# A change to a kernel

A Trainium2 kernel in raw Bass. Each change is traced through the code before it is run; then its result is given, and at the end why.

## The inputs

From the reference program:

~~~python
D_MODEL = 1024
BATCH = 1
SEQ = 512
DEPTH = 2
CHUNK = 64
Q_BLOCK = 128
N_MIXERS = 3
D_FF = 2816
EPS = 1e-6
A_HEADS = 8
A_KV_HEADS = 2
A_GROUP = A_HEADS // A_KV_HEADS
A_HEAD_DIM = 128
IDX_HEADS = 8
IDX_DIM = 64
TOPK_MAX = 256
A_SIZES = (A_HEADS * A_HEAD_DIM, A_KV_HEADS * A_HEAD_DIM, A_KV_HEADS * A_HEAD_DIM, IDX_HEADS * IDX_DIM, IDX_DIM, IDX_HEADS)
B_HEADS = 8
B_HEAD_DIM = 128
B_SIZES = (B_HEADS * B_HEAD_DIM, B_HEADS * B_HEAD_DIM, B_HEADS * B_HEAD_DIM, B_HEADS, B_HEADS * B_HEAD_DIM)
C_HEADS = 4
C_KEY_DIM = D_MODEL // 2
C_VAL_DIM = D_MODEL
C_HK = C_KEY_DIM // C_HEADS
C_HV = C_VAL_DIM // C_HEADS
C_GATE_RANK = 16
C_GATE_TAU = 16.0
C_SIZES = (C_KEY_DIM, C_KEY_DIM, C_VAL_DIM, C_VAL_DIM, C_GATE_RANK)
N_A = len(range(0, DEPTH, N_MIXERS))
N_B = len(range(1, DEPTH, N_MIXERS))
N_C = len(range(2, DEPTH, N_MIXERS))
kernel_name = "hybrid_dsa_fox_gla_macaron_adaln"
_drawn_inputs = setup_inputs
def setup_inputs(seed: int = 0) -> dict:
    key = jax.random.key(seed)
    ks = jax.random.split(key, 24)
    nrm = lambda k, shape, s: jax.random.normal(k, shape, jnp.float32) * s
    D = D_MODEL
    return {
        "x": nrm(ks[0], (BATCH, SEQ, D), 1.0),
        "c": nrm(ks[1], (BATCH, D), 1.0),
        "mod_w": nrm(ks[2], (DEPTH, D, 9 * D), 0.5 * D ** -0.5),
        "mod_b": nrm(ks[3], (DEPTH, 9 * D), 0.02),
        "ffn1_w_gu": nrm(ks[4], (DEPTH, D, 2 * D_FF), D ** -0.5),
        "ffn1_w_down": nrm(ks[5], (DEPTH, D_FF, D), D_FF ** -0.5),
        "ffn2_w_gu": nrm(ks[6], (DEPTH, D, 2 * D_FF), D ** -0.5),
        "ffn2_w_down": nrm(ks[7], (DEPTH, D_FF, D), D_FF ** -0.5),
        "post_gain": 1.0 + nrm(ks[8], (DEPTH, D), 0.02),
        "dsa_w_in": nrm(ks[9], (N_A, D, sum(A_SIZES)), D ** -0.5),
        "dsa_q_gain": 1.0 + nrm(ks[10], (N_A, A_HEAD_DIM), 0.02),
        "dsa_k_gain": 1.0 + nrm(ks[11], (N_A, A_HEAD_DIM), 0.02),
        "dsa_w_out": nrm(ks[12], (N_A, A_HEADS * A_HEAD_DIM, D), (A_HEADS * A_HEAD_DIM) ** -0.5),
        "fox_w_in": nrm(ks[13], (N_B, D, sum(B_SIZES)), D ** -0.5),
        "fox_f_bias": jax.random.uniform(ks[14], (N_B, B_HEADS), jnp.float32, 1.0, 4.0),
        "fox_q_gain": 1.0 + nrm(ks[15], (N_B, B_HEAD_DIM), 0.02),
        "fox_k_gain": 1.0 + nrm(ks[16], (N_B, B_HEAD_DIM), 0.02),
        "fox_w_out": nrm(ks[17], (N_B, B_HEADS * B_HEAD_DIM, D), (B_HEADS * B_HEAD_DIM) ** -0.5),
        "gla_w_in": nrm(ks[18], (N_C, D, sum(C_SIZES)), D ** -0.5),
        "gla_w_gate_up": nrm(ks[19], (N_C, C_GATE_RANK, C_KEY_DIM), C_GATE_RANK ** -0.5),
        "gla_b_gate": nrm(ks[20], (N_C, C_KEY_DIM), 0.1),
        "gla_o_gain": 1.0 + nrm(ks[21], (N_C, C_HV), 0.02),
        "gla_w_out": nrm(ks[22], (N_C, C_VAL_DIM, D), C_VAL_DIM ** -0.5),
    }
def setup_inputs(seed=0):
    import zlib
    import numpy as np
    out = dict(_drawn_inputs(seed))
    spreads = {}
    factors = {'dsa_q_gain': 8.0, 'dsa_k_gain': 8.0, 'fox_q_gain': 21.596, 'fox_k_gain': 8.0}
    for name, (base, spread) in spreads.items():
        noise = np.random.default_rng([zlib.crc32(name.encode()), seed]).standard_normal(out[name].shape)
        drawn = base * np.exp(spread * noise) if base else spread * noise
        out[name] = __import__('jax').numpy.asarray(drawn.astype(out[name].dtype))
    for name, factor in factors.items():
        out[name] = (out[name] * factor).astype(out[name].dtype)
    return out
~~~

## The kernel

This version passes the check below. Parts that the changes do not touch are left out, as marked.

~~~python
from contextlib import ExitStack
import concourse.bass as bass
from concourse import mybir
from concourse.alu_op_type import AluOpType as ALU
F32 = mybir.dt.float32
F32R = mybir.dt.float32r
BF16 = mybir.dt.bfloat16
ACT = mybir.ActivationFunctionType
P = 128
D = 1024
SEQ = 512
KT = D // P
NB = SEQ // P
# ... lines 14 to 16 left out
EPS = 1e-6
HEADS = 8
# ... lines 19 to 28 left out
TAKEN = -3e38
RING = 4
MODC = 512
MOD_COLS = 9 * D // P
# ... lines 33 to 38 stand in the diff
FFN_UNITS = 2 * FF_TILES + 3 * KT
DSA_UNITS = 5 + 2 * KV_HEADS + HEADS + KT
FOX_UNITS = 1 + 4 * HEADS + KT
FFN_BASE = [0, FFN_UNITS + DSA_UNITS, 2 * FFN_UNITS + DSA_UNITS, 3 * FFN_UNITS + DSA_UNITS + FOX_UNITS]
# ... lines 43 to 58 left out
def build(nc, x, c, mod_w, mod_b, ffn1_w_gu, ffn1_w_down, ffn2_w_gu, ffn2_w_down, post_gain,
# ... lines 60 to 62 left out
    with ctx:
        def sb(name, shape, dt=F32):
            return ctx.enter_context(nc.sbuf_tensor(name, shape, dt))
        def sem(name):
            return ctx.enter_context(nc.semaphore(name))
# ... lines 68 to 70 left out
        xT = sb("xT", [P, KT, SEQ])
        h_hi = sb("h_hi", [P, KT, SEQ], F32R)
        h_lo = sb("h_lo", [P, KT, SEQ], F32R)
        hid_hi = sb("hid_hi", [P, KT, SEQ], F32R)
        hid_lo = sb("hid_lo", [P, KT, SEQ], F32R)
        mod_raw = sb("mod_raw", [P, 2, 2, MODC])
        mod_acc = sb("mod_acc", [P, MODC])
        act_tmp = sb("act_tmp", [P, 2, SEQ])
        dve_tmp = sb("dve_tmp", [P, 2, SEQ])
# ... lines 80 to 85 stand in the diff
        ones = sb("ones", [P, P])
        minus_half = sb("minus_half", [P, NB * HEADS])
        modb = sb("modb", [P, 2 * MOD_COLS])
        modc = sb("modc", [P, 2 * MOD_COLS])
        cols = sb("cols", [P, 28])
        cond = sb("cond", [P, KT])
        scale1 = sb("scale1", [P, KT])
# ... lines 93 to 95 left out
        var = sb("var", [P, 2, NB * HEADS])
        rstd = sb("rstd", [P, 2, NB * HEADS])
# ... lines 98 to 104 left out
        qk = sb("qk", [P, 4, SEQ], F32R)
# ... lines 106 to 111 left out
        def piece(at, n):
            return arena[:, at:at + n]
        x_in = piece(0, NB * D).rearrange("p (b n) -> p b n", b=NB)
        rows = piece(4096, 128)
        modb_rows = piece(4224, 256).rearrange("p (l n) -> p l n", l=2)
        y_out = piece(0, NB * D).rearrange("p (b n) -> p b n", b=NB)
        mod_row = [ssum[0:1, :], sq[0:1, 0, :]]
        first_acc = [mod_acc, piece(4480, MODC)]
# ... lines 120 to 122 left out
        x_slot = [tiles_of(piece(2 * MODC * s, 2 * MODC)) for s in range(NB)]
        raw_slot = [mod_raw[:, s, :, :] for s in range(2)]
        spare_slot = tiles_of(piece(4992, 2 * MODC))
        mod_slots = (raw_slot + [wraw_slot[2], wraw_slot[3]]
                     + [wraw_slot[0], wraw_slot[1], act_tmp[:, :, :], spare_slot]
                     + [dve_tmp[:, :, :]] + x_slot
                     + [raw_slot[1], act_tmp[:, :, :], spare_slot])
        mask = piece(0, KEYS)
        iq = piece(1280, 4 * SEQ).rearrange("p (t n) -> p t n", t=4)
        relu = piece(3328, 2 * SEQ).rearrange("p (t n) -> p t n", t=2)
        ikx = piece(4352, SEQ)
        ikd = piece(4864, SEQ)
# ... lines 135 to 140 stand in the diff
        fox_nb = piece(2560, 2 * SEQ).rearrange("p (t n) -> p t n", t=2)
        fox_S = [piece(3584, KEYS), piece(4864, KEYS)]
        cum = piece(4864, SEQ)
        cum_hi, cum_lo = hid_hi[0:HEADS, KT - 1, :], hid_lo[0:HEADS, KT - 1, :]
        bank = [ctx.enter_context(nc.psum_tensor(f"bank{i}", [P, SEQ], F32)) for i in range(8)]
        S_BANK, T_BANK, KV_BANK, STAT, RB, MODB, OB, VB = (4, 5), (6, 2), (2, 3), 3, 6, 5, 7, 4
        K_BANK = (2, 6)
        raw_in = [sem(f"raw_in{s}") for s in range(RING)]
        hi_ready, lo_ready, unit_done, evicted = sem("hi_ready"), sem("lo_ready"), sem("unit_done"), sem("evicted")
        x_load, small_load, const_ready, bf_ready = sem("x_load"), sem("small_load"), sem("const_ready"), sem("bf_ready")
        rows_turned, cols_ready, cond_ready = sem("rows_turned"), sem("cols_ready"), sem("cond_ready")
# ... lines 152 to 159 stand in the diff
        normed, h_rounded, h_ready = sem("normed"), sem("h_rounded"), sem("h_ready")
        act_out, hid_rounded, hid_ready = sem("act_out"), sem("hid_rounded"), sem("hid_ready")
        posted = sem("posted")
        linked = sem("linked")
        ik_spread, iw_turned, dots_done, relu_ready, relu_used = (
            sem("ik_spread"), sem("iw_turned"), sem("dots_done"), sem("relu_ready"), sem("relu_used"))
        qk_sq, qk_stat, k_rb, k_ready = sem("qk_sq"), sem("qk_stat"), sem("k_rb"), sem("k_ready")
        v_turned, v_rounded, v_ready = sem("v_turned"), sem("v_rounded"), sem("v_ready")
        q_rounded, qk_normed, qk_rounded = sem("q_rounded"), sem("qk_normed"), sem("qk_rounded")
        s_done, masked, negmax_ready, exp_done, p_ready = (
            sem("s_done"), sem("masked"), sem("negmax_ready"), sem("exp_done"), sem("p_ready"))
        p_turned, pt_rounded, pt_ready = sem("p_turned"), sem("pt_rounded"), sem("pt_ready")
# ... lines 172 to 177 stand in the diff
        def dn(f):
            return (ffn1_w_down, ffn2_w_down)[f % 2][f // 2]
        def blocks(w, r0, k, c0, n):
            return w[r0:r0 + k * P, bass.ds(c0, n)].rearrange("(k p) n -> p k n", p=P)
# ... lines 182 to 192 left out
        def _(sp):
# ... lines 194 to 220 left out
            for f in range(16):
# ... lines 222 to 225 left out
                if f == 14:
                    sp.wait_ge(mod_direct, 1)
# ... lines 228 to 244 left out
        def _(pool):
            pool.memset(ident[:, :], 0.0).then_inc(const_ready, 1)
            pool.memset(causal[:, :], 0.0).then_inc(const_ready, 1)
            pool.memset(ones[:, :], 1.0).then_inc(const_ready, 1)
# ... lines 249 to 254 left out
            def fill(c0, i, q):
                layer, col = c0 // MOD_CHUNKS, (c0 % MOD_CHUNKS) * MODC + i * MODC
                if 4 * c0 + q >= 18:
                    pool.wait_ge(mod_step, 2 * (4 * (c0 - PE_CHUNKS) + q - 1) + i * 8)
                pool.dma_start(mod_raw[:, q % 2, :, :], blocks(mod_w[layer], 2 * q * P, 2, col, MODC))\
# ... lines 260 to 263 left out
                        fill(c0, i, q)
            def job(j, n, at=0):
                pool.wait_ge(var_ready, j + 1)
                pool.tensor_tensor(rstd[:, j % 2, at:at + n], var[:, j % 2, at:at + n], minus_half[:, 0:n], ALU.pow)\
# ... lines 268 to 274 stand in the diff
            job(1, 4)
            pool.wait_ge(evicted, DSA_BASE + 5)
            pool.dma_start(ikd[64:128, :], ikx[0:64, :]).then_inc(ik_spread, 16)
            pool.dma_start(act_tmp[0:8, 0, :], ikx[64:72, :]).then_inc(ik_spread, 16)
            job(2, 8)
            def lo(n):
                pool.wait_ge(hi_ready, n + 1)
                pool.tensor_tensor(wlo[:, n % RING, :, :], wraw[:, n % RING, :, :],
                                   whi[:, n % RING, :, :].bitcast(F32), ALU.subtract).then_inc(lo_ready, 1)
            pool.wait_ge(lo_ready, DSA_BASE + 12)
            for j in range(HEADS):
                if j == HEADS - 1:
                    job(3, NB * EARLY)
                lo(DSA_BASE + 12 + j)
# ... lines 289 to 294 left out
            chunks(28, 36)
            job(8, 4)
            for j in range(HEADS):
                job(9 + j, 8)
# ... lines 299 to 304 stand in the diff
            def hi(s, i=0):
                if s >= UNITS:
                    return
                act.wait_ge(raw_in[s % RING], 16 * (s // RING + 1) + 16 * i)
                if s >= RING:
                    act.wait_ge(unit_done, s - RING + 1 + RING * i)
                act.activation(whi[:, s % RING, :, :], wraw[:, s % RING, :, :], ACT.Copy).then_inc(hi_ready, 1)
# ... lines 312 to 322 stand in the diff
                for k in range(KT):
                    act.wait_ge(normed, KT * v + k + 1)
                    act.activation(h_hi[:, k, :], dve_tmp[:, k % 2, :], ACT.Identity, bias=modc[:, sh + k:sh + k + 1],
                                   scale=1.0).then_inc(h_rounded, 1)
            def ffn(f, st):
                for t, (f0, k) in enumerate(THIRDS):
                    up, down = third_units(f, t)
                    def up_body(up, i, h0):
                        for q in range(2):
# ... lines 332 to 339 left out
                            act.activation(hid_hi[:, bass.ds(i * 2 + h0 + q, 1), :], dve_tmp[:, q:q + 1, :], ACT.Copy)\
# ... lines 341 to 347 left out
                            up_body(up, i, 0)
                    if t < 2:
                        with act.Fori(0, 2) as i:
                            for q in range(4):
# ... lines 352 to 361 stand in the diff
                slot = J % len(S)
                sb_ = S[slot][:, BOFF[b]:BOFF[b] + (b + 1) * P]
                act.activation(sb_, sb_, ACT.Exp, bias=negmax[:, slot, b:b + 1], scale=1.0,
                               accum_out=rowsum[:, slot, b:b + 1]).then_inc(exp_done, 1)
# ... lines 366 to 371 left out
            act.dma_start(rows[0:8, :], c[0, :].rearrange("(k p) -> k p", p=P)).then_inc(c_load, 16)
            act.wait_ge(c_turned, 1)
            act.activation(cond[:, :], bank[RB][:, 0:KT], ACT.Silu).then_inc(cond_ready, 1)
# ... lines 375 to 381 left out
            for k in range(KT):
                act.wait_ge(xt_done, k + 1)
                act.activation(xT[:, k, :], bank[k % 4][:, :], ACT.Copy).then_inc(xt_copied, 1)
            for k in range(KT):
                act.wait_ge(xt_copied, k + 1)
                square(0, k)
            act.wait_ge(stat_done, 1)
            for r in range(PE_CHUNKS):
                act.wait_ge(mod_direct, r + 1)
                act.activation(mod_row[r], bank[r][0:1, :], ACT.Copy).then_inc(row_ready, 1)
# ... lines 392 to 404 left out
            for g in range(KV_HEADS):
                act.wait_ge(unit_done, U + 6 + g)
                act.activation(sq[:, g, :], bank[(U + 5 + g) % 2][:, :], ACT.Square).then_inc(qk_sq, 1)
# ... lines 408 to 425 left out
            for j in range(HEADS):
# ... lines 427 to 429 left out
                act.activation(sq[:, j % 2, :], bank[n % 2][:, :], ACT.Square).then_inc(qk_sq, 1)
                act.activation(hid_hi[:, j, :], bank[n % 2][:, :], ACT.Copy, scale=cols[:, 24:25]).then_inc(q_rounded, 1)
# ... lines 432 to 436 left out
            for j in range(HEADS + 3):
# ... lines 438 to 441 left out
                        exps(j - 1, dsa_S, b)
                if j >= 3:
                    act.wait_ge(pv_done, j - 2)
                    act.activation(hid_hi[:, j - 3, :], bank[OB][:, :], ACT.Copy).then_inc(hid_rounded, 1)
# ... lines 446 to 454 stand in the diff
            U = FOX_BASE
            act.wait_ge(unit_done, U + 1)
            hi(U + 4)
            act.wait_ge(fz_ready, 1)
            z_small = dve_tmp[0:HEADS, 1, :]
            act.activation(z_small, z_small, ACT.Exp).then_inc(ls_ready, 1)
            act.wait_ge(ls_ready, 1)
            act.activation(z_small, z_small, ACT.Ln, bias=ones[0:HEADS, 0:1], scale=1.0).then_inc(ls_ready, 1)
            def fox_units(j):
                n = U + 1 + 4 * j
                for q in range(2):
# ... lines 466 to 468 left out
                    act.activation(act_tmp[:, q, :], bank[(n + q) % 2][:, :], ACT.Square).then_inc(qk_sq, 1)
                    hi(n + q + 4)
                act.wait_ge(nb_done, j + 1)
                act.activation(fox_nb[:, j % 2, :], bank[OB][:, :], ACT.Copy).then_inc(nb_ready, 1)
# ... lines 473 to 485 left out
            for j in range(HEADS + 1):
# ... lines 487 to 493 left out
                if j:
                    act.wait_ge(gated, j)
                    act.activation(hid_hi[:, j - 1, :], dve_tmp[:, 1, :], ACT.Copy).then_inc(hid_rounded, 1)
# ... lines 497 to 506 left out
        def _(dve):
            links = [0]
            def link(ins):
                links[0] += 1
                ins.then_inc(linked, 1)
                dve.wait_ge(linked, links[0])
            def lo(s, i=0):
                if s >= UNITS:
                    return
                dve.wait_ge(hi_ready, s + 1 + RING * i)
                dve.tensor_tensor(wlo[:, s % RING, :, :], wraw[:, s % RING, :, :], whi[:, s % RING, :, :].bitcast(F32),
                                  ALU.subtract).then_inc(lo_ready, 1)
            def mod_add(acc, src, k, done):
                if k == 0:
                    ins = dve.tensor_scalar(acc, src, cond[:, 0:1], None, ALU.mult)
                else:
                    dve.wait_ge(mod_step, done)
                    ins = dve.scalar_tensor_tensor(out=acc, in0=src, scalar=cond[:, k:k + 1], in1=acc, op0=ALU.mult,
                                                   op1=ALU.add)
# ... lines 526 to 538 left out
                    mod_add(first_acc[ch][:, 0:MODC], mod_slots[f][:, k % 2, :], k, 8 * ch + k)
            def mod_keep(c0, i):
                dve.wait_ge(mod_summed, c0 + 1 + i)
                dve.tensor_tensor(modc[:, bass.ds(4 * c0 + i * 4, 4)], bank[MODB][:, 0:4],
# ... lines 543 to 551 stand in the diff
                link(dve.tensor_copy(root[:, j % 2, 0, 0:n], rstd[:, j % 2, 0:n]))
                dve.tensor_tensor(root[:, j % 2, 1, 0:n], rstd[:, j % 2, 0:n], root[:, j % 2, 0, 0:n].bitcast(F32),
# ... lines 554 to 569 stand in the diff
                    dve.scalar_tensor_tensor(out=h_lo[:, k, :], in0=dve_tmp[:, k % 2, :],
                                             scalar=modc[:, base + k:base + k + 1],
                                             in1=h_hi[:, k, :].bitcast(F32), op0=ALU.add, op1=ALU.subtract)\
                        .then_inc(h_ready, 1)
# ... lines 574 to 580 stand in the diff
                lower(KT - 1)
            def make_gate(layer, which):
                base = MOD_COLS * layer + 3 * KT * which + 2 * KT
                dve.wait_ge(mod_kept, (base + KT) // 4)
                link(dve.tensor_scalar(gate[:, :], modc[:, base:base + KT], 0.5, None, ALU.mult))
            def add_x(s, d, i, g):
                dve.wait_ge(unit_done, s + 1 + 4 * i)
                dve.scalar_tensor_tensor(out=xT[:, bass.ds(i * 4 + d, 1), :], in0=bank[s % 4][:, :].unsqueeze(1),
                                         scalar=g[:, bass.ds(i * 4 + d, 1)], in1=xT[:, bass.ds(i * 4 + d, 1), :],
                                         op0=ALU.mult, op1=ALU.add).then_inc(evicted, 1)
# ... lines 591 to 596 stand in the diff
                plan = mod_plan(f)
                for t, (f0, k) in enumerate(THIRDS):
                    up, down = third_units(f, t)
                    tile0 = HID_BASE[("ffn", f)] + f0
                    pair0 = PAIR_BASE[f] + f0
                    mod_up, mod_down = plan.get(("up", t)), plan.get(("down", t))
                    def up_body(i):
                        for q in range(2):
# ... lines 605 to 608 left out
                            dve.tensor_tensor(dve_tmp[:, q, :], act_tmp[:, q, :], bank[(s + 1) % 4][:, :], ALU.mult)\
                                .then_inc(evicted, 2)
                            lo(s + 4, i)
                            dve.wait_ge(hid_rounded, tile0 + q + 1 + 2 * i)
                            dve.tensor_tensor(hid_lo[:, bass.ds(i * 2 + q, 1), :], dve_tmp[:, q:q + 1, :],
                                              hid_hi[:, bass.ds(i * 2 + q, 1), :].bitcast(F32), ALU.subtract)\
                                .then_inc(hid_ready, 1)
                            lo(s + 5, i)
# ... lines 617 to 622 left out
                    if t < 2:
                        with dve.Fori(0, 2) as i:
                            for q in range(4):
# ... lines 626 to 628 left out
                                lo(down + q + 4, i)
                            if mod_down is not None:
                                mod_keep(mod_down, i)
                    else:
                        down_stats(down, st, gate)
            def post(st, layer):
                spread_rstd(st)
                for d in range(KT):
                    at = 8 + KT * layer + d
                    dve.scalar_tensor_tensor(out=xT[:, d, :], in0=xT[:, d, :], scalar=cols[:, at:at + 1],
                                             in1=bank[RB][:, :], op0=ALU.mult, op1=ALU.mult).then_inc(posted, 1)
            def mask_rows(J, S, b, bias, scale):
# ... lines 641 to 644 left out
                dve.tensor_tensor_reduce(out=S[slot][:, BOFF[b]:BOFF[b] + w], in0=bank[S_BANK[b % 2]][:, 0:w],
                                         in1=bias, scale=scale, scalar=-3e38, op0=ALU.add, op1=ALU.max,
                                         accum_out=rowmax[:, slot, b:b + 1]).then_inc(masked, 1)
            def negate_max(J, S):
                slot = J % len(S)
                dve.wait_ge(masked, NB * (J + 1))
                dve.tensor_scalar(negmax[:, slot, :], rowmax[:, slot, :], -1.0, None, ALU.mult)\
                    .then_inc(negmax_ready, 1)
            def invert_sums(J, S):
                slot = J % len(S)
                dve.wait_ge(exp_done, NB * (J + 1))
                link(dve.reciprocal(rowinv[:, slot, :], rowsum[:, slot, :]))
            def normalise(J, S, b):
                slot = J % len(S)
                sb_ = S[slot][:, BOFF[b]:BOFF[b] + (b + 1) * P]
                dve.tensor_scalar(sb_, sb_, rowinv[:, slot, b:b + 1], None, ALU.mult).then_inc(p_ready, 1)
# ... lines 661 to 674 left out
            for d in range(KT):
                add_sq(0, d)
            first_ops(1)
            spread_rstd(0)
            dve.wait_ge(rows_turned, 1)
            dve.tensor_copy(modb[:, :], bank[4][:, 32:32 + 2 * MOD_COLS])
            dve.tensor_copy(cols[:, :], bank[4][:, 0:28]).then_inc(cols_ready, 1)
# ... lines 682 to 703 stand in the diff
            ffn(0, 1)
            norm(1, 1, 0, 1)
            U = DSA_BASE
            for n in range(4):
                dve.wait_ge(unit_done, U + max(n + 1, 2))
                dve.tensor_copy(iq[:, n, :], bank[(U + n) % 2][:, :]).then_inc(evicted, 1)
                lo(U + 4 + n)
            dve.wait_ge(unit_done, U + 5)
            dve.tensor_copy(ikx[0:72, :], bank[(U + 4) % 2][0:72, :]).then_inc(evicted, 1)
            for g in range(KV_HEADS):
                dve.wait_ge(qk_sq, g + 1)
                dve.tensor_scalar(dsa_k[:, g, :], bank[(U + 5 + g) % 2][:, :], kgain[:, 0:1], None, ALU.mult)\
                    .then_inc(evicted, 1)
                lo(U + 8 + g)
            dve.wait_ge(iw_turned, 1)
            link(dve.tensor_scalar(iw[:, :], bank[T_BANK[0]][:, 0:NB * 8], float(IDX_HEADS * IDX_DIM) ** -0.5, None,
                                   ALU.mult))
            for m in range(3 * IDX_HEADS):
# ... lines 722 to 725 left out
                if head == 0:
                    ins = dve.tensor_scalar(sc, relu[:, m % 2, 0:w], iw[:, at:at + 1], None, ALU.mult)
                else:
                    dve.wait_ge(relu_used, m)
                    ins = dve.scalar_tensor_tensor(out=sc, in0=relu[:, m % 2, 0:w], scalar=iw[:, at:at + 1], in1=sc,
                                                   op0=ALU.mult, op1=ALU.add)
                ins.then_inc(relu_used, 1)
            lo(U + 10)
            link(dve.memset(mask[:, 0:P], 0.0))
            link(dve.memset(mask[0:CHUNK, P - CHUNK:P], MASKED))
            dve.wait_ge(qk_stat, 1)
            dve.tensor_scalar(var[:, 0, 0:8], bank[STAT][:, 0:8], 1.0, HD * EPS, ALU.mult, ALU.add)\
                .then_inc(var_ready, 1)
            def top_k(b, r0, r1):
                w = (b + 1) * P
                sc = mask[:, BOFF[b]:BOFF[b] + w]
                if r0 == 0:
                    link(dve.memset(mask[0:CHUNK, BOFF[b] + w - CHUNK:BOFF[b] + w], OUTSIDE))
                for r in range(r0, r1):
                    link(dve.max(top8[:, :], sc))
                    link(dve.match_replace(out=sc, in_to_replace=top8[:, :], in_values=sc, imm_value=TAKEN))
                if r1 == TOPK // 8:
                    link(dve.tensor_scalar(sc, sc, (TAKEN + OUTSIDE) / 2, MASKED, ALU.is_gt, ALU.mult))
            top_k(1, 0, 4)
            split_roots(2, 2 * NB)
            for g in range(KV_HEADS):
                dve.wait_ge(k_rb, g + 1)
                dve.tensor_tensor(dsa_k[:, g, :], dsa_k[:, g, :], bank[K_BANK[g]][:, :], ALU.mult)\
# ... lines 754 to 758 left out
            lo(U + 11)
            pieces = [(1, 4, 10), (1, 10, 16), (2, 0, 5), (2, 5, 10), (2, 10, 16), (3, 0, 4), (3, 4, 8), (3, 8, 12)]
            for j in range(HEADS):
                if j == EARLY + 1:
                    dve.wait_ge(qk_stat, 1 + EARLY)
                    dve.tensor_scalar(var[:, 1, 0:NB * EARLY], bank[STAT][:, 0:NB * EARLY], 1.0, HD * EPS, ALU.mult,
                                      ALU.add).then_inc(var_ready, 1)
# ... lines 766 to 768 left out
                dve.scalar_tensor_tensor(out=hid_lo[:, j, :], in0=bank[n % 2][:, :], scalar=cols[:, 24:25],
                                         in1=hid_hi[:, j, :].bitcast(F32), op0=ALU.mult, op1=ALU.subtract)\
# ... lines 771 to 773 left out
            dve.tensor_scalar(var[:, 0, NB * EARLY:], bank[STAT][:, NB * EARLY:NB * HEADS], 1.0, HD * EPS, ALU.mult,
                              ALU.add).then_inc(var_ready, 1)
            top_k(3, 14, 16)
            dve.wait_ge(rstd_ready, 4)
            for j in range(HEADS + 3):
                if j == EARLY:
                    dve.wait_ge(rstd_ready, 5)
# ... lines 781 to 784 left out
                for b in range(NB):
                    if j >= 3 and b < NB - 1:
                        split_pt(j - 3, b + 1)
                    if j < HEADS:
                        at = NB * j + b
                        mask_rows(j, dsa_S, b, mask[:, BOFF[b]:BOFF[b] + (b + 1) * P],
                                  rstd[:, int(j < EARLY), at:at + 1])
# ... lines 792 to 795 left out
                if j == 1:
# ... lines 797 to 799 left out
                    lo(U + 20)
                if j >= 3:
                    dve.wait_ge(hid_rounded, HID_BASE["dsa"] + j - 2)
                    dve.tensor_tensor(hid_lo[:, j - 3, :], bank[OB][:, :], hid_hi[:, j - 3, :].bitcast(F32),
                                      ALU.subtract).then_inc(hid_ready, 1)
# ... lines 805 to 814 stand in the diff
            z, z_small = dve_tmp[0:HEADS, 0, :], dve_tmp[0:HEADS, 1, :]
            dve.wait_ge(unit_done, U + 1)
            dve.memset(sq[0:HEADS, 0, :], 1.0)
            dve.tensor_scalar(z, bank[U % 2][0:HEADS, :], f_bias[:, 0:1], None, ALU.add).then_inc(evicted, 1)
            dve.wait_ge(evicted, U + 1)
            dve.scalar_tensor_tensor(out=z_small, in0=z, scalar=-1.0, in1=z, op0=ALU.mult, op1=ALU.min)\
                .then_inc(fz_ready, 1)
            lo(U + 4)
            dve.wait_ge(ls_ready, 2)
            link(dve.scalar_tensor_tensor(out=z, in0=z, scalar=0.0, in1=z_small, op0=ALU.min, op1=ALU.subtract))
            link(dve.tensor_tensor_scan(cum[0:HEADS, :], sq[0:HEADS, 0, :], z, 0.0, ALU.mult, ALU.subtract))
            link(dve.tensor_copy(cum_hi, cum[0:HEADS, :]))
            dve.tensor_tensor(cum_lo, cum[0:HEADS, :], cum_hi.bitcast(F32), ALU.subtract).then_inc(cum_ready, 1)
            def fox_units(j):
                n = U + 1 + 4 * j
                for q, g in enumerate((cols[:, 26:27], kgain[:, 1:2])):
# ... lines 831 to 833 left out
                    dve.tensor_scalar(fox_qk[:, q, :], bank[(n + q) % 2][:, :], g, None, ALU.mult).then_inc(evicted, 1)
                    lo(n + q + 4)
                dve.wait_ge(qk_stat, 10 + j)
                dve.tensor_scalar(var[:, (9 + j) % 2, 0:8], bank[STAT][:, 0:8], 1.0, HD * EPS, ALU.mult, ALU.add)\
                    .then_inc(var_ready, 1)
                split_roots(9 + j, 2 * NB)
                for q in range(2):
                    dve.wait_ge(k_rb, 3 + 2 * j + q)
                    dve.tensor_tensor(fox_qk[:, q, :], fox_qk[:, q, :], bank[KV_BANK[q]][:, :], ALU.mult)\
# ... lines 843 to 848 left out
                lo(n + 6)
                if j == 0:
                    lo(n + 7)
            fox_units(0)
            for j in range(HEADS + 1):
# ... lines 854 to 865 left out
                if 1 <= j < HEADS:
                    lo(U + 1 + 4 * j + 7)
                if j:
                    dve.wait_ge(pv_done, J)
                    dve.wait_ge(hid_ready, HID_BASE["fox"] + j - 1)
                    dve.tensor_tensor(dve_tmp[:, 1, :], bank[OB][:, :], fox_sig[:, (j - 1) % 2, :], ALU.mult)\
                        .then_inc(gated, 1)
                    dve.wait_ge(hid_rounded, HID_BASE["fox"] + j)
                    dve.tensor_tensor(hid_lo[:, j - 1, :], dve_tmp[:, 1, :], hid_hi[:, j - 1, :].bitcast(F32),
# ... lines 875 to 882 left out
            norm(5, 6, 1, 2)
            ffn(3, 7)
            post(7, 1)
# ... lines 886 to 890 left out
        def _(pe):
            def three(dst, s, k, hi_, lo_, first, last):
                w = s % RING
                pe.matmul(dst, whi[:, w, k, :], hi_, start=first, stop=False)
                pe.matmul(dst, whi[:, w, k, :], lo_, start=False, stop=False)
                return pe.matmul(dst, wlo[:, w, k, :], hi_, start=False, stop=last)
            def unit(s, i, dst, K, A_hi, A_lo, free, ready=None):
# ... lines 898 to 900 left out
                for k in range(K):
                    if ready is not None:
                        pe.wait_ge(hid_ready, ready + k + 1)
                    ins = three(dst, s, k, A_hi[:, k, :], A_lo[:, k, :], k == 0, k == K - 1)
# ... lines 905 to 915 left out
            def mod_sum(c0, i):
                pe.wait_ge(mod_step, 8 * (c0 - PE_CHUNKS + 1) + 8 * i)
                pe.wait_ge(mod_kept, c0 + i)
                for q in range(4):
                    ins = pe.matmul(bank[MODB][:, q:q + 1], mod_acc[:, q * P:(q + 1) * P], ones[:, 0:1], start=True,
                                    stop=True)
                ins.then_inc(mod_summed, 1)
            def first_sum(ch):
                pe.wait_ge(mod_step, 8 * (ch + 1))
                for q in range(4):
                    ins = pe.matmul(bank[MODB][:, 4 * ch + q:4 * ch + q + 1], first_acc[ch][:, q * P:(q + 1) * P],
                                    ones[:, 0:1], start=True, stop=True)
                ins.then_inc(mod_summed, 1)
            def first_direct(ch, tiles):
                for k in range(tiles):
                    f = 4 * FIRST_CHUNKS.index(ch) + k // 2
                    if k % 2 == 0:
                        pe.wait_ge(mod_first[f], 16)
                    ins = pe.matmul(bank[ch - 2][0:1, :], cond[:, k:k + 1], mod_slots[f][:, k % 2, :], start=(k == 0),
                                    stop=(k == tiles - 1))
                ins.then_inc(mod_direct, 1)
# ... lines 937 to 943 stand in the diff
                                    stop=(ch == 2))
                    if ch == 3:
                        ins = pe.matmul(dst, mod_acc[:, q * P:(q + 1) * P], ones[:, 0:1], start=False, stop=True)
                ins.then_inc(mod_summed, 1)
            def spread(dst, j, at):
                for b in range(NB):
                    for part in range(2):
                        column = root[:, j % 2, part, at + b:at + b + 1].broadcast_to([P, P])
                        ins = pe.matmul(dst[:, b * P:(b + 1) * P], column, ident_r[:, :], start=(part == 0),
# ... lines 953 to 969 stand in the diff
                    up, down = third_units(f, t)
                    mod_up, mod_down = plan.get(("up", t)), plan.get(("down", t))
                    def up_body(i, first):
                        for q in range(2):
# ... lines 974 to 1008 left out
            def pv(J, v):
                pe.wait_ge(pt_ready, NB * (J + 1))
                for t in range(NB):
                    cols_ = slice(TOFF[t], TOFF[t] + (NB - t) * P)
                    for n, (V, PT) in enumerate(((v_hi, pt_hi), (v_hi, pt_lo), (v_lo, pt_hi))):
                        ins = pe.matmul(bank[OB][:, t * P:SEQ], V[:, v, t, :], PT[:, cols_], start=(t == n == 0),
# ... lines 1015 to 1017 left out
            pe.wait_ge(c_load, 16)
            pe.transpose(bank[RB][:, 0:KT], rows[0:KT, :], ident[0:KT, 0:KT]).then_inc(c_turned, 1)
# ... lines 1020 to 1029 left out
            first_direct(2, KT)
            stat(0)
            pe.wait_ge(small_load, 16 * 8)
            pe.transpose(bank[4][:, 0:28], rows[0:28, :], ident[0:28, 0:28])
            for l in range(2):
                ins = pe.transpose(bank[4][:, 32 + MOD_COLS * l:32 + MOD_COLS * (l + 1)], modb_rows[0:MOD_COLS, l, :],
                                   ident[0:MOD_COLS, 0:MOD_COLS])
# ... lines 1037 to 1043 stand in the diff
            U = DSA_BASE
            pair(U, 0, (U % 2, (U + 1) % 2), U, 1)
            for n in range(2, 7):
                unit(U + n, 0, bank[(U + n) % 2][:, :], KT, h_hi, h_lo, U + n - 1)
            pe.wait_ge(ik_spread, 32)
# ... lines 1049 to 1061 left out
            for g in range(KV_HEADS):
                for b in range(NB):
                    ins = pe.matmul(bank[STAT][:, NB * g + b:NB * g + b + 1], sq[:, g, b * P:(b + 1) * P],
                                    ones[:, 0:1], start=True, stop=True)
            ins.then_inc(qk_stat, 1)
            unit(U + 7, 0, bank[(U + 7) % 2][:, :], KT, h_hi, h_lo, U + 6)
            def dsa_q_stat(j):
                pe.wait_ge(qk_sq, 3 + j)
                if j == 0:
                    pe.wait_ge(var_ready, 3)
                if j == EARLY:
                    pe.wait_ge(var_ready, 4)
                for b in range(NB):
                    ins = pe.matmul(bank[STAT][:, NB * j + b:NB * j + b + 1], sq[:, j % 2, b * P:(b + 1) * P],
                                    ones[:, 0:1], start=True, stop=True)
                ins.then_inc(qk_stat, 1)
            for j in range(HEADS):
# ... lines 1079 to 1082 left out
                if j == 0:
                    pe.wait_ge(root_ready, 3)
                    for g in range(KV_HEADS):
                        spread(bank[K_BANK[g]], 2, NB * g).then_inc(k_rb, 1)
# ... lines 1087 to 1094 left out
            def score(dst, q_hi, q_lo, k_hi, k_lo, last):
                pe.matmul(dst, q_hi, k_hi, start=True, stop=False)
                pe.matmul(dst, q_hi, k_lo, start=False, stop=False)
                return pe.matmul(dst, q_lo, k_hi, start=False, stop=last)
# ... lines 1099 to 1120 left out
                heads(j, 3, lambda b: dsa_score(j, b), lambda t: turn_p(j - 3, dsa_S, t), pv_of)
            for d in range(KT):
                s = U + 17 + d
                unit(s, 0, bank[s % 4][:, :], KT, hid_hi, hid_lo, s - 1, HID_BASE["dsa"] if d == 0 else None)
# ... lines 1125 to 1131 stand in the diff
            pair(U, 0, (U % 2, (U + 1) % 2), U, 4)
            def fox_units(j):
                n = U + 1 + 4 * j
                if j:
# ... lines 1136 to 1142 left out
                pe.matmul(bank[OB][:, :], head, cum_hi, start=True, stop=False)
                pe.matmul(bank[OB][:, :], head, cum_lo, start=False, stop=True).then_inc(nb_done, 1)
                pe.wait_ge(qk_sq, 12 + 2 * j)
                for q in range(2):
                    for b in range(NB):
                        ins = pe.matmul(bank[STAT][:, NB * q + b:NB * q + b + 1], act_tmp[:, q, b * P:(b + 1) * P],
                                        ones[:, 0:1], start=True, stop=True)
                ins.then_inc(qk_stat, 1)
                unit(n + 2, 0, bank[n % 2][:, :], KT, h_hi, h_lo, n + 1)
                pe.wait_ge(root_ready, 8 + j)
                for q in range(2):
                    spread(bank[KV_BANK[q]], 9 + j, NB * q).then_inc(k_rb, 1)
# ... lines 1155 to 1161 left out
            def fox_score(j, b):
# ... lines 1163 to 1167 left out
                dst = bank[S_BANK[b % 2]]
                score(dst[:, 0:w], qk[:, 0, b * P:w], qk[:, 2, b * P:w], qk[:, 1, 0:w], qk[:, 3, 0:w], False)
                pe.matmul(dst[:, b * P:w], ident_b[:, :], causal[:, :], start=False, stop=True).then_inc(s_done, 1)
# ... lines 1171 to 1191 left out
            stat(6)
            ffn(3, 5)
            stat(7)
            for d in range(KT):
                pe.wait_ge(posted, KT + d + 1)
                if d >= 4:
                    pe.wait_ge((y_copied_a, y_copied_d)[d % 2], d // 2 - 1)
                for b in range(NB):
                    ins = pe.transpose(bank[d % 4][:, b * P:(b + 1) * P], xT[:, d, b * P:(b + 1) * P], ident[:, :])
# ... lines 1201 to 1206 left out
def kernel(**inputs):
# ... lines 1208 to 1217 left out
    args.append(nc.dram_tensor("out_0_dram", (1, SEQ, D), _mybir.dt.float32, kind="ExternalOutput").ap())
# ... lines 1219 to 1221 left out
~~~

## The check

Each version is built for the chip and then run in the instruction-level simulator with its race detector on. The run must end, and the outputs must be finite and agree with the reference within bounds. A version can fail by a data race, a semaphore race, a deadlock, NaN or inf, wrong values, a read of memory that it has not written, or a refusal by the build. The simulator fills memory that was never written with NaN and refuses most reads of bytes that still belong to an earlier tile. The race detector takes semaphore waits and drains, with what follows from them, as order. Queue order serves between TensorE's matmuls and transposes, except in the row-tile case below; on another engine it does not order a compute instruction's write after an earlier compute instruction's read, whatever the distance. It also counts as data races, when nothing orders them, two engines on one PSUM bank and 32-partition quadrant, reads included; two matmuls from different row tiles of one tiling mode into one bank and quadrant; and two Pool instructions in which different Q7 cores both read or both write the same 16 partitions, the cores being counted from each operand's start partition. A wait on an engine's compute instruction covers its earlier compute instructions. Most reads of SBUF or PSUM bytes last written under another tensor's name are refused, padding included.

## Change 1, to the kernel above

~~~diff
--- before.py
+++ after.py
@@ -33,6 +33,7 @@
 MOD_CHUNKS = 9 * D // MODC
 FIRST_CHUNKS = (0, 2, 1, 3)
 PE_CHUNKS = 2
+PE_TILES = 2
 BOFF = [0, 128, 384, 768]
 KEYS = 1280
 TOFF = [0, 512, 896, 1152]
@@ -80,6 +81,8 @@
         sq = sb("sq", [P, 2, SEQ])
         ssum = sb("ssum", [P, SEQ])
         ident = sb("ident", [P, P])
+        gain_scale = sb("gain_scale", [P, KT])
+        gain_sums = sb("gain_sums", [P, NB])
         ident_r = sb("ident_r", [P, P], F32R)
         ident_b = sb("ident_b", [P, P], BF16)
         causal = sb("causal", [P, P], BF16)
@@ -135,6 +138,7 @@
         dsa_k = piece(5376, 2 * SEQ).rearrange("p (t n) -> p t n", t=2)
         dsa_vT = piece(1280, 2 * SEQ).rearrange("p (t n) -> p t n", t=2)
         dsa_S = [piece(KEYS * (1 + n), KEYS) for n in range(4)]
+        gain_sum, gain_sq = piece(0, SEQ), piece(SEQ, 2 * SEQ).rearrange("p (t n) -> p t n", t=2)
         fox_qk = piece(0, 2 * SEQ).rearrange("p (t n) -> p t n", t=2)
         fox_vT = piece(1024, SEQ)
         fox_sig = piece(1536, 2 * SEQ).rearrange("p (t n) -> p t n", t=2)
@@ -152,8 +156,8 @@
         xt_done, xt_copied = sem("xt_done"), sem("xt_copied")
         mod_in = [sem(f"mod_in{s}") for s in range(2)]
         mod_first = [sem(f"mod_first{s}") for s in range(16)]
-        c_load, c_turned, mod_direct, row_ready, mod_half = (
-            sem("c_load"), sem("c_turned"), sem("mod_direct"), sem("row_ready"), sem("mod_half"))
+        c_load, c_turned, mod_direct, row_ready, mod_rest = (
+            sem("c_load"), sem("c_turned"), sem("mod_direct"), sem("row_ready"), sem("mod_rest"))
         mod_step, mod_summed, mod_kept = sem("mod_step"), sem("mod_summed"), sem("mod_kept")
         sq_ready, ssum_added, stat_done = sem("sq_ready"), sem("ssum_added"), sem("stat_done")
         var_ready, rstd_ready, root_ready, rb_ready = sem("var_ready"), sem("rstd_ready"), sem("root_ready"), sem("rb_ready")
@@ -172,6 +176,7 @@
         pv_done, gated = sem("pv_done"), sem("gated")
         fz_ready, ls_ready, cum_ready = sem("fz_ready"), sem("ls_ready"), sem("cum_ready")
         nb_done, nb_ready = sem("nb_done"), sem("nb_ready")
+        gsq_ready, gsum_added = sem("gsq_ready"), sem("gsum_added")
         y_turned, y_copied_a, y_copied_d, stored = sem("y_turned"), sem("y_copied_a"), sem("y_copied_d"), sem("stored")
         def gu(f):
             return (ffn1_w_gu, ffn2_w_gu)[f % 2][f // 2]
@@ -268,7 +273,7 @@
                     .then_inc(rstd_ready, 1)
             job(0, 4)
             pool.wait_ge(mod_step, 16)
-            pool.wait_ge(mod_direct, 2)
+            pool.wait_ge(mod_rest, 2)
             for q in range(4):
                 fill(4, 0, q)
             chunks(5, 16)
@@ -299,6 +304,8 @@
             job(17, 4)
             job(18, 4)
         NORM_JOB = [0, 1, 5, 6, 7, 8, 17, 18]
+        SUMS_BEFORE = [0, 1, 2, 3, 3, 4, 5, 6]
+        POST_RB = 4
         ROOTS_BEFORE = [0, 1, 3, 4, 5, 6, 15, 16]
         @block.scalar
         def _(act):
@@ -312,11 +319,11 @@
             def square(st, d):
                 if d == 0:
                     if st:
-                        act.wait_ge(stat_done, st)
+                        act.wait_ge(stat_done, SUMS_BEFORE[st])
                     act.activation(ssum[:, :], xT[:, 0, :], ACT.Square).then_inc(sq_ready, 1)
                 else:
                     if d >= 3:
-                        act.wait_ge(ssum_added, 6 * st + d - 2)
+                        act.wait_ge(ssum_added, 6 * SUMS_BEFORE[st] + d - 2)
                     act.activation(sq[:, d % 2, :], xT[:, d, :], ACT.Square).then_inc(sq_ready, 1)
             def round_h(v, layer, which):
                 sh = MOD_COLS * layer + 3 * KT * which
@@ -352,10 +359,17 @@
                                 hi(down + q + 4, i)
                     else:
                         down_stats(down, st)
+            def gain_square(d):
+                if d >= 3:
+                    act.wait_ge(gsum_added, d - 2)
+                dst = gain_sum if d == 0 else gain_sq[:, d % 2, :]
+                act.activation(dst, xT[:, d, :], ACT.Square, scale=cols[:, 8 + d:9 + d]).then_inc(gsq_ready, 1)
             def down_stats(down, st):
                 for d in range(KT):
                     act.wait_ge(evicted, down + d + 1)
                     square(st, d)
+                    if st == 3:
+                        gain_square(d)
                     hi(down + d + 4)
             def exps(J, S, b):
                 act.wait_ge(negmax_ready, J + 1)
@@ -446,9 +460,6 @@
             down_stats(U + 17, 2)
             round_h(2, 0, 2)
             ffn(1, 3)
-            for d in range(KT):
-                act.wait_ge(posted, d + 1)
-                square(4, d)
             round_h(3, 1, 0)
             ffn(2, 5)
             round_h(4, 1, 1)
@@ -543,9 +554,9 @@
                                   modb[:, bass.ds(4 * c0 + i * 4, 4)], ALU.add).then_inc(mod_kept, 1)
             def add_sq(st, d):
                 if 1 <= d <= 6:
-                    dve.wait_ge(sq_ready, KT * st + d + 1)
+                    dve.wait_ge(sq_ready, KT * SUMS_BEFORE[st] + d + 1)
                     if d >= 2:
-                        dve.wait_ge(ssum_added, 6 * st + d - 1)
+                        dve.wait_ge(ssum_added, 6 * SUMS_BEFORE[st] + d - 1)
                     dve.tensor_tensor(ssum[:, :], ssum[:, :], sq[:, d % 2, :], ALU.add).then_inc(ssum_added, 1)
             def split_roots(j, n):
                 dve.wait_ge(rstd_ready, j + 1)
@@ -554,16 +565,36 @@
                                   ALU.subtract).then_inc(root_ready, 1)
             def spread_rstd(st):
                 j = NORM_JOB[st]
-                dve.wait_ge(stat_done, st + 1)
+                dve.wait_ge(stat_done, SUMS_BEFORE[st] + 1)
                 dve.tensor_scalar(var[:, j % 2, 0:NB], bank[OB][:, 0:NB], 1.0 / D, EPS, ALU.mult, ALU.add)\
                     .then_inc(var_ready, 1)
                 split_roots(j, NB)
                 dve.wait_ge(rb_ready, st + 1)
-            def norm(v, st, layer, which):
+            def spread_both():
+                j, n = NORM_JOB[3] % 2, NORM_JOB[4] % 2
+                dve.wait_ge(stat_done, 4)
+                link(dve.tensor_scalar(gain_sums[:, :], bank[OB][:, NB:2 * NB], 1.0 / D, None, ALU.mult))
+                dve.tensor_scalar(var[:, j, 0:NB], bank[OB][:, 0:NB], 1.0 / D, EPS, ALU.mult, ALU.add)\
+                    .then_inc(var_ready, 1)
+                dve.wait_ge(rstd_ready, NORM_JOB[3] + 1)
+                link(dve.tensor_tensor(gain_sums[:, :], gain_sums[:, :], rstd[:, j, 0:NB], ALU.mult))
+                link(dve.tensor_tensor(gain_sums[:, :], gain_sums[:, :], rstd[:, j, 0:NB], ALU.mult))
+                dve.tensor_scalar(var[:, n, 0:NB], gain_sums[:, :], EPS, None, ALU.add).then_inc(var_ready, 1)
+                split_roots(NORM_JOB[3], NB)
+                dve.wait_ge(rstd_ready, NORM_JOB[4] + 1)
+                link(dve.tensor_tensor(rstd[:, n, 0:NB], rstd[:, n, 0:NB], rstd[:, j, 0:NB], ALU.mult))
+                split_roots(NORM_JOB[4], NB)
+                dve.wait_ge(rb_ready, 5)
+            def norm(v, st, layer, which, fused=False):
                 base = MOD_COLS * layer + 3 * KT * which
                 dve.wait_ge(mod_kept, (base + 2 * KT) // 4)
                 link(dve.tensor_scalar(scale1[:, :], modc[:, base + KT:base + 2 * KT], 1.0, None, ALU.add))
-                if st:
+                column = scale1
+                if fused:
+                    column = gain_scale
+                    link(dve.tensor_tensor(gain_scale[:, :], scale1[:, :], cols[:, 8:8 + KT], ALU.mult))
+                    spread_both()
+                elif st:
                     spread_rstd(st)
                 def lower(k):
                     dve.wait_ge(h_rounded, KT * v + k + 1)
@@ -574,7 +605,7 @@
                 for k in range(KT):
                     if k >= 2:
                         dve.wait_ge(h_ready, KT * v + k - 1)
-                    dve.scalar_tensor_tensor(out=dve_tmp[:, k % 2, :], in0=xT[:, k, :], scalar=scale1[:, k:k + 1],
+                    dve.scalar_tensor_tensor(out=dve_tmp[:, k % 2, :], in0=xT[:, k, :], scalar=column[:, k:k + 1],
                                              in1=bank[RB][:, :], op0=ALU.mult, op1=ALU.mult).then_inc(normed, 1)
                     if k:
                         lower(k - 1)
@@ -591,6 +622,12 @@
             def down_stats(down, st, g):
                 for d in range(KT):
                     add_sq(st, d - 1)
+                    if st == 3 and 2 <= d:
+                        dve.wait_ge(gsq_ready, d)
+                        if d > 2:
+                            dve.wait_ge(gsum_added, d - 2)
+                        dve.tensor_tensor(gain_sum, gain_sum, gain_sq[:, (d - 1) % 2, :], ALU.add)\
+                            .then_inc(gsum_added, 1)
                     add_x(down + d, d, 0, g)
                     lo(down + d + 4)
             def ffn(f, st):
@@ -682,22 +719,22 @@
             dve.wait_ge(cols_ready, 1)
             dve.tensor_scalar(kgain[:, 0:1], cols[:, 25:26], float(HD) ** 0.5, None, ALU.mult)
             link(dve.tensor_scalar(kgain[:, 1:2], cols[:, 27:28], float(HD) ** 0.5, None, ALU.mult))
-            for k in range(KT // 2, KT):
+            for k in range(PE_TILES, KT):
                 if k % 2 == 0:
                     dve.wait_ge(mod_first[12 + k // 2], 16)
                 src = mod_slots[12 + k // 2][:, k % 2, :]
-                if k == KT // 2:
+                if k == PE_TILES:
                     dve.wait_ge(mod_summed, 1)
                     ins = dve.tensor_scalar(mod_acc[:, :], src, cond[:, k:k + 1], None, ALU.mult)
                 else:
-                    dve.wait_ge(mod_half, k - KT // 2)
+                    dve.wait_ge(mod_rest, k - PE_TILES)
                     ins = dve.scalar_tensor_tensor(out=mod_acc[:, :], in0=src, scalar=cond[:, k:k + 1],
                                                    in1=mod_acc[:, :], op0=ALU.mult, op1=ALU.add)
-                ins.then_inc(mod_half, 1)
+                ins.then_inc(mod_rest, 1)
+            lo(0)
+            lo(1)
             dve.wait_ge(mod_summed, 4)
             dve.tensor_tensor(modc[:, 0:16], bank[MODB][:, 0:16], modb[:, 0:16], ALU.add).then_inc(mod_kept, 4)
-            lo(0)
-            lo(1)
             norm(0, 0, 0, 0)
             lo(2)
             lo(3)
@@ -805,10 +842,11 @@
             down_stats(U + 17, 2, modc[:, 5 * KT:6 * KT])
             norm(2, 2, 0, 2)
             ffn(1, 3)
-            post(3, 0)
+            norm(3, 3, 1, 0, fused=True)
             for d in range(KT):
-                add_sq(4, d)
-            norm(3, 4, 1, 0)
+                dve.scalar_tensor_tensor(out=xT[:, d, :], in0=xT[:, d, :], scalar=cols[:, 8 + d:9 + d],
+                                         in1=bank[POST_RB][:, :], op0=ALU.mult, op1=ALU.mult).then_inc(posted, 1)
+            dve.wait_ge(posted, KT)
             ffn(2, 5)
             norm(4, 5, 1, 1)
             U = FOX_BASE
@@ -937,7 +975,7 @@
             def row_to_columns(ch):
                 pe.wait_ge(row_ready, ch - 1)
                 if ch == 3:
-                    pe.wait_ge(mod_half, KT // 2)
+                    pe.wait_ge(mod_rest, KT - PE_TILES)
                 for q in range(4):
                     dst = bank[MODB][:, 4 * ch + q:4 * ch + q + 1]
                     ins = pe.matmul(dst, mod_row[ch - 2][:, q * P:(q + 1) * P], ones[0:1, 0:1], start=True,
@@ -953,17 +991,29 @@
                                         stop=(part == 1))
                 return ins
             def stat(st):
-                pe.wait_ge(ssum_added, 6 * (st + 1))
+                pe.wait_ge(ssum_added, 6 * (SUMS_BEFORE[st] + 1))
                 for b in range(NB):
                     pe.matmul(bank[OB][:, b:b + 1], ssum[:, b * P:(b + 1) * P], ones[:, 0:1], start=(b == 0),
                               stop=False, skip_group_check=True)
-                pe.wait_ge(sq_ready, KT * (st + 1))
+                if st == 3:
+                    pe.wait_ge(gsum_added, 6)
+                    for b in range(NB):
+                        pe.matmul(bank[OB][:, NB + b:NB + b + 1], gain_sum[:, b * P:(b + 1) * P], ones[:, 0:1],
+                                  start=False, stop=False, skip_group_check=True)
+                    pe.wait_ge(gsq_ready, KT)
+                    for b in range(NB):
+                        pe.matmul(bank[OB][:, NB + b:NB + b + 1], gain_sq[:, 1, b * P:(b + 1) * P], ones[:, 0:1],
+                                  start=False, stop=True, skip_group_check=True)
+                pe.wait_ge(sq_ready, KT * (SUMS_BEFORE[st] + 1))
                 for b in range(NB):
                     ins = pe.matmul(bank[OB][:, b:b + 1], sq[:, 1, b * P:(b + 1) * P], ones[:, 0:1], start=False,
                                     stop=True, skip_group_check=True)
                 ins.then_inc(stat_done, 1)
                 pe.wait_ge(root_ready, ROOTS_BEFORE[st] + 1)
-                spread(bank[RB], NORM_JOB[st], 0).then_inc(rb_ready, 1)
+                spread(bank[POST_RB if st == 3 else RB], NORM_JOB[st], 0).then_inc(rb_ready, 1)
+                if st == 3:
+                    pe.wait_ge(root_ready, ROOTS_BEFORE[4] + 1)
+                    spread(bank[RB], NORM_JOB[4], 0).then_inc(rb_ready, 1)
             def ffn(f, v):
                 plan = mod_plan(f)
                 for t, (f0, k) in enumerate(THIRDS):
@@ -1037,7 +1087,7 @@
             ins.then_inc(rows_turned, 1)
             row_to_columns(2)
             first_sum(1)
-            first_direct(3, KT // 2)
+            first_direct(3, PE_TILES)
             row_to_columns(3)
             ffn(0, 0)
             stat(1)
@@ -1125,7 +1175,6 @@
             stat(2)
             ffn(1, 2)
             stat(3)
-            stat(4)
             ffn(2, 3)
             stat(5)
             U = FOX_BASE
~~~

### Trace

1. Hunks in order.
- `PE_TILES = 2`: new constant.
- `gain_scale` [P,8] and `gain_sums` [P,4]: new SBUF, 48 bytes per partition.
- `gain_sum` and `gain_sq`: arena views over 0..512 and 512..1536.
- Semaphores: `mod_half` becomes `mod_rest`; `gsq_ready` and `gsum_added` are new.
- Pool: its wait before `fill(4, 0, q)` moves from `mod_direct` 2 to `mod_rest` 2.
- `SUMS_BEFORE`, `POST_RB = 4`: new; `SUMS_BEFORE` enters the counts in `square`, `add_sq`, `spread_rstd` and `stat`.
- ACT: `gain_square` added in `down_stats` for st 3; the squares of st 4 are removed.
- DVE: `spread_both`, a fused `norm`, gain adds in `down_stats`, the post scaling moved after the norm, `lo(0)`/`lo(1)` moved up, modulation loop from k=2.
- PE: `stat(3)` gains columns 4..7 of bank 7 and two spreads (banks 4 and 6); `stat(4)` is gone; `first_direct(3, PE_TILES)`.

2. Modulation chunk 3. `FIRST_CHUNKS.index(3)` is 3, so PE reads f=12 (k=0,1) and stops at k=1. DVE takes k=2..7 from f=13, 14, 15, waiting `mod_first[13]`, `[14]`, `[15]` at even k. In `mod_slots`, index 12 is `x_slot[3]`, 13 is `raw_slot[1]`, 14 is `act_tmp` and 15 the spare. Each tile is summed once. At k=2 the wait `mod_summed` 1 protects `mod_acc` from `first_sum(0)`. At k=3 the wait is `mod_rest` 1, at k=7 it is 5, and the total is 6. PE waits `KT - PE_TILES` = 6. The counts agree.

3. Can Pool overwrite `raw_slot[1]` too early? Its second reader moved from PE to DVE. DVE's k=2 and k=3 raise `mod_rest` to 1 and 2, and Pool waits for 2; the reads of f=0 and f=1 are under `mod_step` 16. The loop on DVE needs no fill of chunk 4, so Pool's wait closes no cycle. All increments of `mod_rest` come from DVE in a chained order.

4. `lo(0)` and `lo(1)` before `mod_summed` 4: could DVE block? They need `hi_ready` 1 and 2 from ACT. The ACT lines issuing those `hi` calls are left out. They had to precede `round_h(0, ...)` already, since `norm` followed the `lo` calls. A block would need ACT or SP to wait for `mod_kept` first; no printed line does so. `row_to_columns(3)` waits on `row_ready` and `mod_rest`, neither produced by the moved calls, and ACT's row copies wait on `stat_done` 1 and `mod_direct`.

5. Gain sums on ACT and DVE, st 3. ACT d=0 writes `gain_sum`, d=1 slot 1, d=2 slot 0. DVE at d=2 waits `gsq_ready` 2 and adds slot 1 (square 1), giving `gsum_added` 1. ACT d=3 waits `gsum_added` 1, then rewrites slot 1. DVE at d=5 waits `gsq_ready` 5 and `gsum_added` 3, then adds slot 0 (square 4). At d=7 it adds slot 0 (square 6), making 6. ACT d=7 waits 5, after square 5 left slot 1. PE adds square 7 from `gain_sq[:, 1]` after `gsq_ready` 8. All eight squares enter once.

6. Deadlock between the two? DVE at d needs ACT's iteration d-1. That needs `evicted` down+d (DVE iteration d-1), `ssum_added` 18+d-3 (`add_sq(3, d-2)`, iteration d-1) and `gsum_added` d-3 (iteration d-2). Everything needed lies earlier on DVE. The `hi` calls before it on ACT need `unit_done` of units already evicted.

7. Arena bytes 0..1536. Earlier holders include `mask` and part of `dsa_S[0]`. ACT's first write follows `evicted` of a down unit; DVE's mask reads precede that, and the unit itself follows PE's reads of the probabilities. Later `fox_qk` is written by DVE, which has waited `rb_ready` 5, after PE's gain matmuls. Views are of one tensor, so the name rule does not bite. `cols` was written by DVE before the `evicted` increments ACT has seen; a column as activation scale is legal, as `cols[:, 24:25]` shows and the Trainium skill's ScalarE page says of per-partition scale.

8. `stat(3)` in bank 7. Only column b=0 has `start=True`. The Trainium skill's PSUM page says this clears the bits of the whole bank in the quadrants written, and a later matmul without the flag overwrites where the bit is clear. Columns 4..7 are therefore overwritten first by `gain_sum`, then accumulate `gain_sq`. No second start follows. DVE reads after `stat_done` 4, given on the last matmul.

9. Counts after removing st 4. `SUMS_BEFORE[5]` = 4: `square(5, 0)` waits `stat_done` 4, `stat(5)` waits `ssum_added` 30 and `sq_ready` 40, `spread_rstd(5)` waits `stat_done` 5. `stat(3)` raises `rb_ready` to 4 and 5, so st 5 still waits for 6. `stat(7)` ends with `ssum_added` 42, seven sums. `posted` still reaches 8 and then 16, as the final transposes expect.

10. `spread_both`. Jobs 6 and 7 use slots 0 and 1. The first `var_ready` is job 6; after `rstd_ready` 7, the gain sum is multiplied twice by r1, then EPS is added, and the second `var_ready` serves job 7. Pool's lines for jobs 6 and 7 are left out. Both still arise in this order with no modulation step on DVE between them, as in the old post and norm. `rstd_ready` 8 precedes the in-place r1·r2, which is linked before `split_roots(7)`. Roots reach 5 and 6; PE waits 5, then 6. Root slot 1 was last read for job 5, whose `rb_ready` DVE has seen.

11. Arithmetic: mean(y²) = r1²·mean(g²x²), and h = x·g·(1+scale)·r1·r2. `cols[:, 8:16]` is layer 0's post gain, matching `at = 8 + KT * layer + d`. The result equals post followed by norm.

12. The moved post write: does DVE overwrite `xT` before norm's reads finish? Queue order does not serve here. `lower(7)` waits `h_rounded` 32; ACT issued that after `normed` 32, which covers all eight reads. ACT's squares are behind PE's waits on `sq_ready` 32 and `gsq_ready` 8. The following `dve.wait_ge(posted, KT)` orders `add_x` in `ffn(2, 5)`.

13. Bank 4 for r1. Its DSA score readers on DVE precede `root_ready` 5, awaited by PE before the spread. DVE reads it after `rb_ready` 5, while `ffn(2)` accumulates in banks 0..3 and mod sums use bank 5. Fox reuses bank 4 only after later DVE results. No second engine meets it there.

14. Operands: each new DVE instruction reads at most one PSUM input, its other inputs are SBUF fp32 from partition 0. The new buffers are written before they are read, each linked. The growth is 48 bytes.

15. Weighing: no fault found. The residual risk is in ACT's omitted lines around the first `hi` calls and Pool's omitted jobs. The riskiest new access, the post write over `xT`, is closed by `dve.wait_ge(h_rounded, KT * v + k + 1)` in `lower(KT - 1)`. The forecast is a pass.

Verdict before the run: it passes the check (chance of passing: 84 in 100).

### Result

The version passed the check.

## Why change 1 passed

A near version failed with a data race:

~~~text
RaceCondition: Single-core race (core 0)
WRITE(mod_raw) without proper synchronization with prior op READ(mod_raw) which is DVE instruction #32, but this WRITE is only synchronized with DVE instructions through #27. The current op is SDMA packets on SWDGE queue 0 (qPoolDynamic) engines 0,1,2,3,4,5,6,7,8,9,10,11,12,13,14,15 (#1 on engine 0).
[cut]
~~~

From that version to this one:

~~~diff
--- before.py
+++ after.py
@@ -274,5 +274,5 @@
             job(0, 4)
             pool.wait_ge(mod_step, 16)
-            pool.wait_ge(mod_direct, 2)
+            pool.wait_ge(mod_rest, 2)
             for q in range(4):
                 fill(4, 0, q)
@@ -847,4 +847,5 @@
                 dve.scalar_tensor_tensor(out=xT[:, d, :], in0=xT[:, d, :], scalar=cols[:, 8 + d:9 + d],
                                          in1=bank[POST_RB][:, :], op0=ALU.mult, op1=ALU.mult).then_inc(posted, 1)
+            dve.wait_ge(posted, KT)
             ffn(2, 5)
             norm(4, 5, 1, 1)
~~~

Change 1 cuts PE's share of chunk 3 from `KT // 2` tiles to `PE_TILES`. The tiles k=2 and k=3 sit in `mod_slots[13]`, which is `raw_slot[1]`, part of `mod_raw`; their reader is now DVE instead of PE. Pool's `fill(4, 0, q)` overwrites `mod_raw`. Before the change `mod_direct` 2 came from `first_direct(3, KT // 2)`, whose matmuls read f=12 and f=13, so that wait covered the slot. Now, of chunk 3's tiles, the same signal covers only f=12, `x_slot[3]`.

`pool.wait_ge(mod_rest, 2)` restores the order: DVE's k=2 and k=3 steps raise `mod_rest` to 1 and 2, so both reads are complete before the refill.

The near version kept `pool.wait_ge(mod_direct, 2)`. Its message has a DMA write of `mod_raw` against a DVE read, #32, with order only through #27. The read is likely one of those two steps, and the write likely the q=1 fill, since q=0 goes to the other half. The rule, from the check's text and the message: a DMA's write needs a wait or a drain, with what follows from them, covering every earlier compute read of the bytes it overwrites.

The other line that differs, `dve.wait_ge(posted, KT)`, has no part in this message; no run of a version lacking only that line is shown.

On a chip. No chip run of this version is shown, and a pass in the simulator leaves that open.

The trace in hindsight. The forecast was right. Step 3 decided it: it saw that "Its second reader moved from PE to DVE" and closed the refill with `mod_rest` 2, exactly what the near version lacked.

Step 6 has a false pairing: "18+d-3 (`add_sq(3, d-2)`, iteration d-1)". That value of `ssum_added` is reached by `add_sq(3, d-3)`, called in DVE iteration d-2. It is still earlier, so no cycle arises. Step 7 writes "Arena bytes 0..1536", but `piece` slices `arena[:, at:at + n]`, so these are elements of a row and not bytes; the overlaps it lists are counted in the same unit and hold.

Step 4 rested on ACT's left-out `hi` calls and step 10 on Pool's left-out jobs; the pass settles both for the check. Step 15 ranked the post write over `xT` as riskiest, while the near run's fault was at the place step 3 closed.

To carry over. When reads of a buffer move from one engine to another, check each wait that guards that buffer's refill: the old engine's signal may still arrive yet no longer cover those reads, and the wait must cover the new reader's completions, by its own signal or by one that follows from it.
